# A change to a kernel

A Trainium2 kernel in raw Bass. Each change is traced through the code before it is run; then its result is given, and at the end why.

## The inputs

From the reference program:

~~~python
D_MODEL = 1024
BATCH = 1
SEQ = 1024
DEPTH = 1
DEC_BATCH = 8
DEC_SEQ = 4
PAST_LEN = 2048
PAGE_SIZE = 128
H_A = 8
DH_A = 64
W_A = H_A * DH_A
Q_BLOCK = 128
H_B = 8
DH_B = 64
W_B = H_B * DH_B
DECAY_LORA = 64
AAA_LORA = 64
GATE_LORA = 128
GN_EPS = 64e-5
N_GROUPS = 4
EXPERTS_PER_GROUP = 8
N_EXPERTS = N_GROUPS * EXPERTS_PER_GROUP
TOP_K_IN_GROUP = 2
D_EXPERT = 256
ROUTE_BLOCK = 256
NORM_EPS = 1e-6
FOX_COLS = 3 * W_A + H_A
RW_COLS = 3 * W_B + DECAY_LORA + AAA_LORA + GATE_LORA
GATE_COLS = 2 * D_MODEL
IN_COLS = FOX_COLS + RW_COLS + GATE_COLS
FOX_SPLITS = (W_A, 2 * W_A, 3 * W_A)
RW_SPLITS = (W_B, 2 * W_B, 3 * W_B, 3 * W_B + DECAY_LORA, 3 * W_B + DECAY_LORA + AAA_LORA)
kernel_name = "fox_rwkv7_hier_moe_step"
~~~

The reference program's inputs, by name, type and shape:

~~~text
x_prompt: float32 [1, 1024, 1024]
x_sample: float32 [8, 4, 1024]
cache_k: float32 [1, 160, 128, 8, 64]
cache_v: float32 [1, 160, 128, 8, 64]
cache_logf: float32 [1, 160, 128, 8]
page_table: int32 [8, 16]
state_wkv: float32 [1, 8, 8, 64, 64]
state_shift: float32 [1, 8, 1792]
norm_mix: float32 [1, 1024]
w_in: float32 [1, 1024, 5384]
b_f: float32 [1, 8]
mu_rw: float32 [1, 1792]
w0: float32 [1, 512]
w2: float32 [1, 64, 512]
a0: float32 [1, 512]
a2: float32 [1, 64, 512]
g2: float32 [1, 128, 512]
k_k: float32 [1, 512]
k_a: float32 [1, 512]
r_k: float32 [1, 8, 64]
lnx_w: float32 [1, 512]
lnx_b: float32 [1, 512]
p_a: float32 [1, 512, 1024]
p_b: float32 [1, 512, 1024]
w_o: float32 [1, 1024, 1024]
norm_ffn: float32 [1, 1024]
w_grp: float32 [1, 1024, 4]
w_exp: float32 [1, 1024, 32]
we_gate: float32 [1, 32, 1024, 256]
we_up: float32 [1, 32, 1024, 256]
we_down: float32 [1, 32, 256, 1024]
norm_final: float32 [1024]
~~~

## The kernel

This version passes the check below. Parts that the changes do not touch are left out, as marked.

~~~python
from contextlib import ExitStack, contextmanager
from itertools import accumulate
import numpy as np
import concourse.bass as bass
from concourse import mybir
P = 128
D = 1024
KD = D // P
SEQ, NB, TS = 1024, 8, 4
NS = NB * TS
NT = SEQ + NS
TT = SEQ // P
NTT = TT + 1
H, DH, W = 8, 64, 512
HP = H // 2
PAST, PAGE = 2048, 128
NPG = PAST // PAGE
NE, GR, EPG, DE = 32, 4, 8, 256
R = 96
EARLY = 2
FIN_ROWS = 224
RW = 3 * W + 64 + 64 + 128
FOX = 3 * W + H
C = 64
NCH = SEQ // C
GATE_N, GATE_RING = NT // 3, 3
SUB = 32
# ... lines 28 to 50 left out
X = mybir.AxisListType.X
# ... lines 52 to 54 left out
VEC_AT, _n = {}, 0
# ... lines 56 to 59 left out
def shape_constants():
# ... lines 61 to 71 left out
    row, key = np.arange(P), np.arange(NS)
# ... lines 73 to 90 left out
CONST_AT, _n = {}, 0
# ... lines 92 to 99 left out
        self.sem, self.n = sem, 0
    def done(self, ins):
        ins.then_inc(self.sem, 1)
        self.n = self.n + 1
# ... lines 104 to 108 left out
def build(nc, a, upto=99):
    with ExitStack() as ctx:
        e = Shared()
        e.nc, e.a, e.ctx = nc, a, ctx
        e.sems, spare = {}, []
        def sem(name):
            if name not in e.sems:
                e.sems[name] = spare.pop() if spare else nc.alloc_semaphore(name=name)
            return e.sems[name]
        e.sem = sem
        e.sb = lambda name, shape, dt=F32: ctx.enter_context(nc.sbuf_tensor(name, shape, dt))
# ... lines 120 to 127 left out
        e.ones = e.sb("ones", [P, SEQ])
# ... lines 129 to 139 left out
        e.gate_d = dram("gate_rows", (2 * KD + HP, P, NT))
# ... lines 141 to 151 left out
        for n, stage in enumerate(STAGES):
            if n <= upto:
                stage(e)
            if n + 1 < len(STAGES):
                done = list(e.sems.values())
                e.sems.clear()
                spare.extend(nc.alloc_semaphore(name=f"stage{n + 1}_{x}") for x in range(SEMAPHORES[n + 1]))
                nc.clear_and_free_semaphores(done)
@contextmanager
def memory(e):
    with ExitStack() as ctx:
        sb = lambda name, shape, dt=F32: ctx.enter_context(e.nc.sbuf_tensor(name, shape, dt))
        ps = lambda name, shape, dt=F32: ctx.enter_context(e.nc.psum_tensor(name, shape, dt))
# ... lines 165 to 182 left out
def stage_fox(e):
    nc, a, sem = e.nc, e.a, e.sem
    N3 = NT // 3
    st = e.steps["dve"]
# ... lines 187 to 215 left out
    with memory(e) as (sb, ps), nc.Block() as block:
# ... lines 217 to 219 left out
        table, index = sb("table", [P, NB * NPG], I32), sb("page_index", [P, NB * NPG], I32)
# ... lines 221 to 229 left out
        spare = v_tok[:].rearrange("p t n -> p (t n)")
# ... lines 231 to 254 left out
        early = [(e.oaT.rearrange("p h n -> p (h n)")[:, NT:NT + 6 * W].rearrange("p (i n) -> p i n", n=W), 6),
# ... lines 256 to 296 left out
        def _(sp):
# ... lines 298 to 327 left out
            for t in range(NTT):
# ... lines 329 to 334 left out
                if t == 5:
                    sp.wait_ge(c_stored, 16)
                    for s in range(2):
                        sp.dma_start(ckb[:, 0, s], e.c_rows[s:s + 1, :].to_broadcast([P, SEQ])).then_inc(ck_loaded[0], 16)
# ... lines 339 to 344 left out
            sp.dma_start(a["logf_out"][0:SEQ, :].rearrange("(t p) h -> p t h", p=P), logf_tok[:, 0:TT, :]).then_inc(stored, 16)
            sp.dma_start(a["logf_out"][SEQ:NT, :], logf_tok[0:NS, TT, :]).then_inc(stored, 16)
            sp.wait_ge(stored, 16 * (NTT + 2))
            for s in range(2):
                sp.dma_start(ckb[:, 1, s], e.c_rows[2 + s:3 + s, :].to_broadcast([P, SEQ])).then_inc(ck_loaded[1], 16)
# ... lines 350 to 358 left out
            for b, used in ((0, 30), (1, 30), (2, 31), (3, 31)):
                sp.wait_ge(pages_used, used)
                sp.dma_start(e.xnT[:, 2 * b:2 * b + 2], e.xn_d[:, 2 * b:2 * b + 2]).then_inc(e.xn_back[b], 16)
        @block.gpsimd
        def _(pool):
# ... lines 364 to 375 left out
            pool.dma_start(table[:], a["page_table"].to_broadcast([P, NB * NPG])).then_inc(table_loaded, 16)
# ... lines 377 to 384 left out
            pool.tensor_scalar(index[:], table[:], float(PAGE), e.c("token")[:, 0:1], ALU.mult, ALU.add).then_inc(index_set, 1)
# ... lines 386 to 406 left out
        def _(pe):
# ... lines 408 to 602 left out
            def values(g, n):
# ... lines 604 to 641 left out
        def _(act):
# ... lines 643 to 674 left out
            act.activation(ex, ex, ACT.Ln, bias=e.ones[0:H, 0:1]).then_inc(ln_ready, 1)
            for t in range(1, NTT):
                keep_values(t)
            def weigh(u, s):
                p, t = UNITS_A[u]
                n, at = (t + 1) * P, (2 * p + s) * TT + t
                act.wait_ge(biased, 2 * u + s + 1)
                act.activation(prob[:, u % 2, s, 0:n], prob[:, u % 2, s, 0:n], ACT.Exp, scale=-1.0,
                               bias=stat[:, u % 2, s, 0:1], accum_out=e.sums[:, at:at + 1]).then_inc(exped, 1)
# ... lines 684 to 693 left out
            for u in range(NU):
# ... lines 695 to 702 left out
                if u % TT == 1 and 1 <= u // TT < HP - 1:
                    p = u // TT + 1
                    act.wait_ge(biased, 2 * TT * (p - 1))
# ... lines 706 to 713 left out
        def _(dve):
            dve.memset(e.ones[:], 1.0).then_inc(ones_set, 1)
# ... lines 716 to 738 left out
            dve.tensor_copy(spread[0:NS, TT], rstd[0:NS, TT:NTT].to_broadcast([NS, P])).then_inc(spread_set, 1)
# ... lines 740 to 834 left out
            def keys(g, n):
# ... lines 836 to 848 left out
                if n == CHUNKS - 1:
# ... lines 850 to 856 left out
                    dve.tensor_reduce(stat_d[:, 9:10], stat_d[:, 0:9], X, ALU.min).then_inc(d_biased, 1)
            def values(g, n):
# ... lines 859 to 888 left out
def stage_rwkv_front(e):
    nc, a, sem = e.nc, e.a, e.sem
# ... lines 891 to 912 left out
    st = e.steps["dve"]
# ... lines 914 to 918 left out
    with memory(e) as (sb, ps), nc.Block() as block:
# ... lines 920 to 922 left out
        last = sb("shift_last", [P, 14, NB + 1])
        t0, t2, t3, t4 = (sb(f"rw_t{n}", [P, NT]) for n in (0, 2, 3, 4))
# ... lines 925 to 935 left out
        def _(sp):
# ... lines 937 to 949 left out
            for n in range(3, len(ORDER) + GATES // 2):
                sp.wait_ge(made, 2 * (n - 1))
                sp.dma_start(w[:, n % 2], a["w_in"][8 + ORDER[n] if n < len(ORDER) else 22 + n - len(ORDER)]).then_inc(w_loaded[n % 2], 16)
                if n < 3 + NTT:
                    sp.dma_start(e.y2_d.rearrange("(u p x) (h d) -> u p (x h) d", p=P, x=2, h=2)[n - 3],
                                 e.const[:, 0:512].unsqueeze(1).to_broadcast([P, 4, 512])).then_inc(y2_filled, 16)
# ... lines 956 to 963 left out
            def store_gate(h):
                j, at = h // 2, slice(h % 2 * HN, h % 2 * HN + HN)
                sp.wait_ge(gate_kept, h + 1)
                sp.dma_start(e.gate_d[j, :, at], (t3, t0)[j][:, at]).then_inc(gate_stored, 16)
# ... lines 968 to 976 left out
            sp.dma_start(a["shift_out"], last[:]).then_inc(stored, 16)
# ... lines 978 to 1055 left out
        def _(act):
            for u in range(NU):
# ... lines 1058 to 1064 left out
                if u in at_z:
# ... lines 1066 to 1069 left out
                    act.activation(quarters(t0[:]), banks, ACT.Sigmoid, bias=e.v("w0")[:, p:p + 1]).then_inc(sg, 1)
# ... lines 1071 to 1109 left out
        def _(dve):
            sums_turned.settle(dve)
            dve.reciprocal(over_sums[:], qp[0:H * TT, 0, 0:P]).then_inc(kept_sums, 1)
# ... lines 1113 to 1117 left out
            def shift(n, d):
# ... lines 1119 to 1122 left out
                dve.tensor_copy(last[:, j, 1:], u[:, SEQ + TS - 1:NT:TS]).then_inc(last_kept, 1)
# ... lines 1124 to 1132 left out
            spare = e.alpha[:, HP - 1], e.beta[:, HP - 1]
# ... lines 1134 to 1137 left out
            for p in range(HP):
# ... lines 1139 to 1157 left out
                dve.tensor_tensor(t1[:, m], t3[:, m], t0[:, m], ALU.subtract).then_inc(cum_ready, 1)
# ... lines 1159 to 1189 left out
def stage_rwkv_scan(e):
    nc, a, sem = e.nc, e.a, e.sem
# ... lines 1192 to 1203 left out
    with memory(e) as (sb, ps), nc.Block() as block:
# ... lines 1205 to 1208 left out
        state, grown = sb("state_t", [P, HP, C]), sb("state_grown", [P, HP, C])
# ... lines 1210 to 1213 left out
        blocks, spare = sb("t_blocks_sb", [P, SUB, SUB]), sb("t_spare", [P, SUB // 2, SUB])
# ... lines 1215 to 1234 left out
        def _(sp):
# ... lines 1236 to 1239 left out
            for n, (kind, x) in enumerate(UNITS):
                if n == len(UNITS) - 1:
                    sp.wait_ge(q["state_ready"], NCH + 1)
                    sp.dma_start(a["wkv_prompt"], state[:]).then_inc(stored, 16)
                sp.wait_ge(q["unit_kept"], n + 1)
                if n == last_gain:
                    sp.dma_start(e.mix_first, a["p_ab"][0, :, 0:HP]).then_inc(e.mix_first_loaded, 16)
                j, third = divmod(x, 3)
                row, r = (j if kind == "gate" else 2 * KD + j), n % GATE_RING
                sp.dma_start(e.gate_d[row, :, third * GATE_N:(third + 1) * GATE_N], gate[:, r]).then_inc(gate_stored[r], 16)
# ... lines 1250 to 1255 left out
        def _(pool):
# ... lines 1257 to 1264 left out
            def store_blocks(g):
# ... lines 1266 to 1269 left out
                for y in range(2):
                    pool.wait_ge(turned, 2 * g + y + 1)
                    for x, b, at in quarters:
                        pool.dma_start(to(1, x, b)[:, y * SUB // 2:(y + 1) * SUB // 2], spare[at]).then_inc(turned_stored, 16)
# ... lines 1274 to 1473 left out
        def _(dve):
            st = e.steps["dve"]
            dve.memset(state[:], 0.0).then_inc(q["state_ready"], 1)
            product = spare[:].rearrange("p i j -> p (i j)")
            def solve(g):
# ... lines 1479 to 1490 left out
                for y in range(2):
# ... lines 1492 to 1494 left out
                    dve.tensor_copy(spare[:], half).then_inc(turned, 1)
                    yield
            def mask_grams(c, b):
# ... lines 1498 to 1500 left out
                dve.tensor_tensor(rt[:, b].rearrange("p y k h n -> p (y k h) n"),
                                  grams_p[:].rearrange("p y k h x n -> p (y k h) x n")[:, :, 0],
                                  e.c("upper_diag").unsqueeze(1).to_broadcast([P, 8, C]), ALU.mult).then_inc(q["kept_g"], 1)
# ... lines 1504 to 1507 left out
            def new_state(c):
                dve.wait_ge(q["made_s"], c + 1)
                dve.tensor_tensor(by_class(grown[:]), by_class(state[:]), s_p, ALU.add).then_inc(q["state_add"], 1)
# ... lines 1511 to 1514 left out
            def centre(c):
                dve.wait_ge(q["made_o"], c + 1)
                dve.reduce_sum(stat[:, 0].rearrange("p (y h) -> p y h", y=2), o_p, X).then_inc(q["gn_sum"], 1)
# ... lines 1518 to 1523 left out
                dve.reduce_sum(stat[:, 1], sqr[:], X).then_inc(q["gn_var"], 1)
            def normalise(c):
# ... lines 1526 to 1528 left out
                dve.tensor_tensor(sqr[:], cent[:], stat[:, 3].unsqueeze(2).to_broadcast([P, HP, C]),
# ... lines 1530 to 1555 left out
def stage_mix(e):
    nc, a, sem = e.nc, e.a, e.sem
    st = e.steps["dve"]
    WA = 5
# ... lines 1560 to 1562 left out
    e.late = e.mix_mem.enter_context(nc.sbuf_tensor("late", [P, KD * (NT + D + GR + NE)], F32))
    e.mixedT = e.late[:, 0:KD * NT].rearrange("p (k n) -> p k n", k=KD)
    e.wo = e.late[:, KD * NT:KD * (NT + D)].rearrange("p (k n) -> p k n", k=KD)
    e.wr = e.late[:, KD * (NT + D):].rearrange("p (k n) -> p k n", k=KD)
    e.select = e.mix_mem.enter_context(nc.sbuf_tensor("select", [P, NS], F32))
    next_loaded, table_zero, gain_loaded, table_set = (sem("wo_loaded"), sem("table_zero"), sem("rs_gain_loaded"),
                                                       sem("table_set"))
    wa_loaded, wb_loaded = [sem(f"mix_wa_loaded{b}") for b in range(WA)], sem("mix_wb_loaded")
# ... lines 1571 to 1573 left out
    made, gated, summed, used = sem("mix_made"), sem("mix_gated"), sem("mix_summed"), sem("mix_used")
    ob_ready = sem("mix_ob_ready")
    state_loaded, state_done, stored = sem("rs_state_loaded"), sem("rs_state_done"), sem("rs_stored")
# ... lines 1577 to 1585 left out
    with memory(e) as (sb, ps), nc.Block() as block:
        wa, wb = sb("mix_wa", [P, WA, HP, P]), sb("mix_wb", [P, KD, HP, P])
        gate = sb("mix_gate", [P, 2, NT])
        gain = sb("rs_gain", [P, HP, NT])
        part = sb("mix_part", [P, 2, HN])
        parts = sb("mix_sample_parts", [P, 512])
        empty = sb("empty", [P, NE * e.CAP // P * 4], I32)
        spare = e.xnT.rearrange("p k n -> p (k n)")
        state = spare[:, 0:2048].rearrange("p (h b v) -> p h b v", h=HP, b=NB)
        uv_m = spare[:, 2048:4096].rearrange("p (h b v) -> p h b v", h=HP, b=NB)
        by_token = lambda x: spare[:, 4096 + 256 * x:4352 + 256 * x].rearrange("p (h v) -> p h v", h=HP)
        by_feature = lambda x: spare[:, 5120 + 128 * x:5248 + 128 * x].rearrange("p (h n) -> p h n", h=HP)
        xs, cur, uv, bg = (by_token(x) for x in range(4))
        rb, al, xt, oT, cent, sq, rstd = (by_feature(x) for x in range(7))
        gs = spare[:, 6192:6704].rearrange("p (r n) -> p r n", n=NS)
# ... lines 1601 to 1609 left out
        heads = [(p, s, slice(64 * s, 64 * s + 64)) for p in range(HP) for s in range(2)]
        low = lambda s: slice(64 * s, 64 * s + NS)
        high = lambda s: slice(64 * s + NS, 64 * s + 64)
# ... lines 1613 to 1635 stand in the diff
            sp.wait_ge(table_set, 16)
            sp.wait_ge(stored, 16)
        @block.gpsimd
# ... lines 1639 to 1641 left out
        def _(pe):
            def product(n, weights, src):
                if n >= NBK:
                    pe.wait_ge(used, n - NBK + 1)
# ... lines 1646 to 1660 left out
            def sum_parts(v):
                pe.wait_ge(select_set, 1)
                pe.wait_ge(parts_kept, v + 1)
                for j in range(HP):
                    mm = pe.matmul(sp_bank[:, v // 2, v % 2 * HP + j], parts[:, j * P:(j + 1) * P], e.select[:],
# ... lines 1666 to 1679 left out
            def from_states():
                pe.wait_ge(state_loaded, 16)
                for p in range(HP):
                    for b in range(NB):
                        at = slice(b * TS, b * TS + TS)
                        for s in range(2):
                            hs = slice(64 * s, 64 * s + 64)
                            pe.matmul(xo[hs, p, :, at], state[hs, p, b, :], e.sample[hs, p:p + 15:14, at],
# ... lines 1688 to 1724 left out
            for j in range(KD):
                if j:
                    pe.wait_ge(wa_loaded[j % WA], 16 * (j // WA + 1))
                else:
                    pe.wait_ge(e.mix_first_loaded, 16)
                if j == 3:
                    pe.wait_ge(wa_loaded[0], 16)
# ... lines 1732 to 1745 left out
            pe.wait_ge(wb_loaded, 16)
# ... lines 1747 to 1759 left out
        def _(act):
            def keep_parts(v):
# ... lines 1762 to 1764 left out
                act.copy(parts[:], parts_p[:]).then_inc(parts_kept, 1)
# ... lines 1766 to 1776 left out
        def _(dve):
# ... lines 1778 to 1805 left out
            def mask_uv():
                dve.wait_ge(u_ready, 8)
                dve.wait_ge(tok_kept, 3)
                for p in range(HP):
                    ins = dve.tensor_tensor(uv_m[:, p], uv[:, p].unsqueeze(1).to_broadcast([P, NB, DH]),
                                            e.c("seq").unsqueeze(2).to_broadcast([P, NB, DH]), ALU.mult)
# ... lines 1812 to 1816 left out
            def add_state(p):
                dve.wait_ge(s_made, p + 1)
                dve.tensor_tensor(state[:, p], state[:, p], (ba, bc)[p % 2][:].rearrange("p (b v) -> p b v", b=NB),
                                  ALU.add).then_inc(s_added, 1)
                dve.wait_ge(s_added, p + 1)
                dve.tensor_tensor(state[:, p], state[:, p], e.sample_decay[:, p].unsqueeze(2).to_broadcast([P, NB, DH]),
# ... lines 1823 to 1827 left out
            def finish():
                dve.wait_ge(root, 1)
                dve.wait_ge(gain_loaded, 16)
# ... lines 1831 to 1836 left out
                for p in range(HP):
                    ob = e.obT[:, p, SEQ:NT]
                    ins = dve.scalar_tensor_tensor(ob, ob, e.v("lnx_b")[:, p:p + 1], gain[:, p, SEQ:NT], ALU.add, ALU.mult)
                ins.then_inc(obs_ready, 1)
            def branch_a(n):
# ... lines 1842 to 1844 left out
                dve.tensor_tensor(e.mixedT[:, j, at:at + HN], gate[:, j % 2, at:at + HN], banks[n % NBK][:],
                                  ALU.mult).then_inc(used, 1)
            def branch_b(n):
# ... lines 1848 to 1853 left out
                dve.tensor_tensor(part[:, m % 2], gate[:, j % 2, at:at + HN], banks[n % NBK][:], ALU.mult).then_inc(used, 1)
                dve.wait_ge(used, n + 1)
# ... lines 1856 to 1860 left out
            for n in range(2 * KD):
                branch_a(n)
                if n in (4, 5, 6, 7):
                    p = n - 4
                    dve.wait_ge(gain_loaded, 16)
                    ob = e.obT[:, p, 0:SEQ]
                    dve.scalar_tensor_tensor(ob, ob, e.v("lnx_b")[:, p:p + 1], gain[:, p, 0:SEQ], ALU.add,
# ... lines 1868 to 1898 left out
            dve.wait_ge(summed, 2 * KD)
            st.then(dve, dve.tensor_tensor(ps_s, gs[:, KD:], sp_bank[:, 1], ALU.mult))
            st.then(dve, dve.tensor_tensor(mixed_s, mixed_s, ps_s, ALU.add))
# ... lines 1902 to 1911 stand in the diff
FINALS = tuple((HALF_ROWS * i, HALF_ROWS) for i in range(2 * (GR - 1))) + tuple(
    (at, P) for at in range(FIN_ROWS * (GR - 1), NT, P))
N_EARLY = 2 * (GR - 1)
BUFFER_OF = (0, 1, 2, 3, 4, 5, 0, 1, 6)
N_BUFFERS = 7
def stage_experts(e):
    nc, a, sem = e.nc, e.a, e.sem
    st = e.steps["dve"]
    NW, NG, TILES = 4, NE // 4, NE * R // P
    NL = NW - EARLY
    BATCHES = ((0, 4), (4, 7), (7, NTT))
# ... lines 1923 to 1926 left out
    x1_stored, h_turned, hT_ready, logits_made, logits_kept = (sem("x1_stored"), sem("h_turned"), sem("hT_ready"),
                                                              sem("logits_made"), sem("logits_kept"))
    r_exp_in, r_exped, r_exp2_in, r_exped2, m_ready, ranked = (sem("r_exp_in"), sem("r_exped"), sem("r_exp2_in"),
                                                              sem("r_exped2"), sem("r_m_ready"), sem("r_ranked"))
# ... lines 1931 to 1937 stand in the diff
    made_gu, silu, acted, a_turned, aT_ready = (sem(f"moe_{n}") for n in ("made_gu", "silu", "acted", "a_turned", "aT_ready"))
    made_y, y_ready = sem("moe_made_y"), sem("moe_y_ready")
    count_set, order_ready, ordered, final_loaded = (sem("count_set"), sem("order_ready"), sem("ordered"),
# ... lines 1941 to 1944 left out
    more = {n: sem(f"more_{n}") for n in ("ent gathered loaded turned hT_act hT_dve made_gu silu acted a_turned aT_ready "
                                          "made_y y_ready scattered go").split()}
    with memory(e) as (sb, ps), nc.Block() as block:
        wgu_early, wd_early = sb("wgu", [P, EARLY, KD, 2 * DE]), sb("wd", [P, EARLY, 2, D])
        wgu_late = e.late[:, 0:NL * KD * 2 * DE].rearrange("p (u k n) -> p u k n", u=NL, k=KD)
        wd_late = e.late[:, NL * KD * 2 * DE:NL * 6 * D].rearrange("p (u k n) -> p u k n", u=NL, k=2)
        wgu = [wgu_early[:, u] for u in range(EARLY)] + [wgu_late[:, u] for u in range(NL)]
        wd = [wd_early[:, u] for u in range(EARLY)] + [wd_late[:, u] for u in range(NL)]
        x = e.late[:, NL * 6 * D:(NL * 6 + NW) * D].rearrange("p (u n) -> p u n", u=NW)
        ent = sb("moe_ent", [P, TILES, 4], I32)
        wo, wr = e.wo, e.wr
        spare = e.obT[:].rearrange("p h n -> p (h n)")
        rhT = spare[:, 2 * D:4 * D].rearrange("p (b k n) -> p b k n", b=2, k=KD)
        y = spare[:, 0:NW * D].rearrange("p (u n) -> p u n", u=NW)
        junk = e.beside_x1[:, 0:D]
        first = e.beside_x1[:, D:2 * D].rearrange("p (c n) -> p c n", c=2)
        hT = e.beside_x1[:, 0:2 * D].rearrange("p (d k n) -> p d k n", d=2, k=KD)
        act_g, act = (e.beside_x1[:, 2 * D + b * 2 * DE:2 * D + (b + 1) * 2 * DE].rearrange("p (d n) -> p d n", d=2)
                      for b in range(2))
        over_x1 = e.x1.rearrange("p t d -> p (t d)")
        pairs_of = lambda v, n: [v[:, b * 2 * D:(b + 1) * 2 * D].rearrange("p (j d) -> p j d", j=2) for b in range(n)]
        fy = (pairs_of(over_x1, 4) + pairs_of(wgu_early[:, 0].rearrange("p k n -> p (k n)"), 2)
              + pairs_of(x.rearrange("p u n -> p (u n)"), 1))
        gain = over_x1[:, 8 * D:9 * D]
# ... lines 1969 to 1976 left out
        el, cand, o1, o2, both, tmp = (n9(n) for n in "el cand o1 o2 both tmp".split())
        prev = sb("r_prev", [P, NTT + 1, NE])
        s = sb("r_small", [P, 16, NTT])
# ... lines 1980 to 1989 stand in the diff
        hp = ps("h_p", [P, 2, 512])
        lp = ps("lg_p", [P, 512])
        rp = ps("rank_p", [P, 512])
        turned_p = hp[:].rearrange("p c (k n) -> p (c k) n", n=P)
        yp, gu, ap = xp[0], [xp[1][:, b] for b in range(2)], lp
        weight = lambda t: ent[:, t, 2:3].bitcast(F32)
        scale = lambda t: ent[:, t, 3:4].bitcast(F32)
# ... lines 1997 to 2000 left out
        def gather_rows(pool, out, token, done):
            pool.indirect_dma_start(out=out, out_offset=None, in_=e.x1_d, in_offset=bass.IndirectOffsetOnAxis(ap=token, axis=0),
                                    bounds_check=NTT * P - 1, oob_is_err=False).then_inc(done, 16)
        def scatter_rows(pool, src, row, done):
            pool.indirect_dma_start(out=e.y2_d, out_offset=bass.IndirectOffsetOnAxis(ap=row, axis=0), in_=src, in_offset=None,
# ... lines 2006 to 2040 left out
        def high_half(eng, d, n, done):
            gain_t = e.v("norm_ffn")[:, half:].unsqueeze(2).to_broadcast([P, half, n])
# ... lines 2043 to 2059 left out
        def _(sp):
# ... lines 2061 to 2063 left out
            sp.dma_start(first_rows[:], a["first_rows"]).then_inc(w_early, 16)
# ... lines 2065 to 2067 left out
            for t in range(NTT):
                sp.wait_ge(added, t + 1)
                sp.dma_start(e.x1_d[t * P:(t + 1) * P, :], e.x1[:, t]).then_inc(x1_stored, 16)
            for u in range(NL):
                sp.dma_start(wgu_late[:, u], a["we_gu"][EARLY + u]).then_inc(gu_loaded[EARLY + u], 16)
            for u in range(NL):
                sp.dma_start(wd_late[:, u], a["we_down"][EARLY + u]).then_inc(wd_loaded[EARLY + u], 16)
            table = e.table_d.rearrange("(g x c) k -> c x g k", x=4, c=e.CAP)
# ... lines 2076 to 2083 stand in the diff
                sp.dma_start(wgu[u], a["we_gu"][ex]).then_inc(gu_loaded[u], 16)
            def load_down(u, ex):
                sp.dma_start(wd[u], a["we_down"][ex]).then_inc(wd_loaded[u], 16)
            for g in range(1, NG):
# ... lines 2088 to 2093 left out
                if g == 1:
                    sp.wait_ge(ordered, 16 * NTT)
                    early = FIN_ROWS * (GR - 1)
                    sp.dma_start(fent[0:HALF_ROWS, 0:N_EARLY], e.order_d[0:early].rearrange("(i p) k -> p i k", p=HALF_ROWS)
                                 ).then_inc(final_loaded, 16)
                    sp.dma_start(fent[:, N_EARLY:], e.order_d[early:].rearrange("(i p) k -> p i k", p=P)).then_inc(final_loaded, 16)
                    sp.wait_ge(x1_stored, 16 * NTT)
                    sp.dma_start(gain, a["norm_final"].to_broadcast([P, D])).then_inc(final_loaded, 16)
# ... lines 2102 to 2107 left out
            def body(m, ex, r):
                sp.wait_ge(more["gathered"], 16 * m + 16)
# ... lines 2110 to 2112 left out
        @block.gpsimd
        def _(pool):
            for i, (t0, t1) in enumerate(BATCHES):
# ... lines 2116 to 2131 stand in the diff
            for t in range(NTT):
                pool.indirect_dma_start(out=e.order_d, out_offset=bass.IndirectOffsetOnAxis(ap=place_of[:, t:t + 1], axis=0),
# ... lines 2134 to 2145 left out
            for t in range(TILES):
# ... lines 2147 to 2161 left out
                scatter_rows(pool, y[:, t % NW], ent[:, t, 1:2], scattered[t % NW])
                if t + NW < TILES:
                    gather_rows(pool, x[:, t % NW], ent[:, t + NW, 0:1], gathered[t % NW])
# ... lines 2165 to 2173 left out
            def body(m, ex, r):
                pool.dma_start(more_ent[:], e.table_d[ds(ex * e.CAP + r * R, R), :]).then_inc(more["ent"], 16)
                pool.wait_ge(more["ent"], 16 * m + 16)
                pool.sem_inc(more["go"], 1)
                gather_rows(pool, x[0:R, 0], more_ent[:, 0:1], more["gathered"])
# ... lines 2179 to 2191 left out
        def _(pe):
            def out(t, part):
                if part == 0 and t >= 2:
                    pe.wait_ge(added, t - 1)
                for k in range(part * half, (part + 1) * half):
                    for c in range(2):
                        mm = pe.matmul(xp[t % 2][:, c], e.mixedT[:, k, (t - 1) * P:t * P], wo[:, k, c * 512:(c + 1) * 512],
# ... lines 2199 to 2201 left out
            def out_sample(part):
                for c in range(2):
                    if part == 0:
                        for k in range(KD):
                            at = slice(k % 4 * NS, k % 4 * NS + NS)
                            mm = pe.matmul(hp[at, c], e.mixedT[:, k, SEQ:NT], wo[:, k, c * 512:(c + 1) * 512],
                                           start=(k < 4), stop=(k >= 4))
                        mm.then_inc(first_made, 1)
                    else:
                        pe.wait_ge(first_kept[c], 1)
                        mm = pe.matmul(xp[0][0:NS, c], e.select[:], first[:, c], start=True, stop=True)
# ... lines 2213 to 2221 left out
            def logits(t):
# ... lines 2223 to 2225 left out
                for k in range(KD):
                    mm = pe.matmul(lp[:, 0:GR + NE], rhT[:, t % 2, k], wr[:, k], start=(k == 0), stop=(k == KD - 1))
                mm.then_inc(logits_made, 1)
            def rank(i):
                t0, t1 = BATCHES[i]
                at = slice(t0 * NE, t1 * NE)
                pe.wait_ge(m_ready, i + 1)
                pe.matmul(rp[:, at], e.c("before"), both[:, t0:t1].rearrange("p t e -> p (t e)"), start=True, stop=False)
                mm = pe.matmul(rp[:, at], e.ones[:, 0:P], prev[:, t0:t1].rearrange("p t e -> p (t e)"), start=False, stop=True)
                if t1 == NTT:
                    mm = pe.matmul(rp[:, 480:480 + NE], e.ones[:, 0:P], prev[:, NTT], start=True, stop=True)
# ... lines 2237 to 2251 stand in the diff
            out_sample(1)
            out(1, 1)
            turn_rows(0)
# ... lines 2255 to 2259 left out
            for t in range(2, NTT):
# ... lines 2261 to 2266 left out
                for i, (_, t1) in enumerate(BATCHES):
# ... lines 2268 to 2271 left out
            rank(len(BATCHES) - 1)
            first_entries(len(BATCHES) - 1)
            def turn(t):
                pe.wait_ge(gathered[t % NW], 16 * (t // NW + 1))
# ... lines 2276 to 2314 left out
            def body(m, ex, r):
                pe.wait_ge(more["gathered"], 16 * m + 16)
# ... lines 2317 to 2329 left out
        def _(act_e):
            def exps(i):
                t0, t1 = BATCHES[i]
                act_e.wait_ge(r_exp_in, i + 1)
                act_e.activation(gd[:, t0:t1], gd[:, t0:t1], ACT.Exp).then_inc(r_exped, 1)
                act_e.wait_ge(r_exp2_in, i + 1)
                act_e.activation(s[:, 8, t0:t1], s[:, 7, t0:t1], ACT.Exp).then_inc(r_exped2, 1)
# ... lines 2337 to 2348 left out
            act_e.activation(x.rearrange("p u (x n) -> p (u x) n", n=P), e.c("ident").unsqueeze(1).to_broadcast([P, NW * KD, P]),
                             ACT.Copy, scale=0.0).then_inc(x_zero, 1)
# ... lines 2351 to 2362 left out
            for t in range(TILES):
# ... lines 2364 to 2367 left out
                if t == 0:
                    act_e.wait_ge(first_ent, 2)
# ... lines 2370 to 2382 left out
        def _(dve):
# ... lines 2384 to 2390 left out
            st.done(dve.memset(nowhere[:, 0:2], NOWHERE / P))
            st.done(dve.memset(nowhere[:, 2:4], 0.0))
            do(dve.memset(prev[:, 0], 0.0))
            def add(t):
# ... lines 2395 to 2397 left out
                dve.tensor_tensor(e.x1[0:n, t], e.x1[0:n, t], xp[t % 2][0:n].rearrange("p c n -> p (c n)"),
                                  ALU.add).then_inc(added, 1)
            def norm(t):
                dve.wait_ge(h_turned, t + 1)
                dve.tensor_tensor(rhT[:, t % 2], turned_p, e.v("norm_ffn").unsqueeze(2).to_broadcast([P, KD, P]),
# ... lines 2403 to 2409 left out
            def choose_group(i):
                t0, t1 = BATCHES[i]
                n, b = t1 - t0, slice(t0, t1)
                G, E = lg[:, b, 0:GR], lg[:, b, GR:]
                w4 = lambda v: v.unsqueeze(2).to_broadcast([P, n, GR])
                by_group = lambda v: v.rearrange("p t (g k) -> p (t g) k", g=GR)
                wide = lambda v: v.rearrange("p t g -> p (t g)").unsqueeze(2).to_broadcast([P, n * GR, EPG])
                dve.wait_ge(logits_kept, t1)
                do(dve.reduce_max(s[:, 0, b], G, X))
                dve.tensor_tensor(gd[:, b], G, w4(s[:, 0, b]), ALU.subtract).then_inc(r_exp_in, 1)
                do(dve.tensor_tensor(eq[:, b], G, w4(s[:, 0, b]), ALU.is_equal))
                do(dve.scalar_tensor_tensor(eq[:, b], eq[:, b], -99.0, e.c("expert_id")[:, 0:GR].unsqueeze(1).to_broadcast([P, n, GR]),
                                            ALU.mult, ALU.add))
                do(dve.tensor_reduce(s[:, 1, b], eq[:, b], X, ALU.min))
# ... lines 2424 to 2426 left out
                do(dve.tensor_tensor(by_group(el[:, b]), by_group(el[:, b]), wide(ohg[:, b]), ALU.mult))
                do(dve.tensor_tensor(by_group(el[:, b]), by_group(el[:, b]), wide(bias4[:, b]), ALU.add))
            def first_largest(i, at, onehot):
                t0, t1 = BATCHES[i]
                n, b = t1 - t0, slice(t0, t1)
                w32 = lambda v: v.unsqueeze(2).to_broadcast([P, n, NE])
                do(dve.reduce_max(s[:, at, b], el[:, b], X))
                do(dve.tensor_tensor(cand[:, b], el[:, b], w32(s[:, at, b]), ALU.is_equal))
                do(dve.scalar_tensor_tensor(cand[:, b], cand[:, b], -99.0, e.c("expert_id").unsqueeze(1).to_broadcast([P, n, NE]),
                                            ALU.mult, ALU.add))
                do(dve.tensor_reduce(s[:, at + 1, b], cand[:, b], X, ALU.min))
                do(dve.tensor_tensor(onehot[:, b], cand[:, b], w32(s[:, at + 1, b]), ALU.is_equal))
            def choose_experts(i):
                t0, t1 = BATCHES[i]
                b = slice(t0, t1)
# ... lines 2442 to 2445 left out
                if t0 == 0:
# ... lines 2447 to 2450 left out
                for t in range(t0, t1):
                    do(dve.tensor_tensor(prev[:, t + 1], prev[:, t], both[:, t], ALU.add))
                dve.sem_inc(m_ready, 1)
            def weigh(i):
                b = slice(*BATCHES[i])
                dve.wait_ge(r_exped, i + 1)
                do(dve.reduce_sum(s[:, 2, b], gd[:, b], X))
                do(dve.reciprocal(s[:, 2, b], s[:, 2, b]))
                dve.wait_ge(r_exped2, i + 1)
                do(dve.tensor_scalar(s[:, 9, b], s[:, 8, b], 1.0, None, ALU.add))
                do(dve.reciprocal(s[:, 9, b], s[:, 9, b]))
                do(dve.scalar_tensor_tensor(s[:, 9, b], s[:, 9, b], 2.0, s[:, 2, b], ALU.mult, ALU.mult))
                do(dve.tensor_tensor(s[:, 10, b], s[:, 9, b], s[:, 8, b], ALU.mult))
                for j, at in enumerate((4, 6)):
                    st.done(dve.tensor_copy(values[:, b, j, 2], s[:, 9 + j, b]))
                    st.done(dve.tensor_copy(values[:, b, j, 3], stat[:, 2, b]))
                    do(dve.tensor_scalar(s[:, at, b], s[:, at, b], 99.0, float(e.CAP), ALU.add, ALU.mult))
            def place(i):
                t0, t1 = BATCHES[i]
                b, first_tile = slice(t0, t1), slice(0, 1)
                rank = rp[:, t0 * NE:t1 * NE].rearrange("p (t e) -> p t e", t=t1 - t0)
# ... lines 2472 to 2474 left out
                else:
                    dve.wait_ge(ent_made, i)
                for j, (o, at) in enumerate(((o1, 4), (o2, 6))):
                    do(dve.tensor_tensor(tmp[:, b], o[:, b], rank, ALU.mult))
                    do(dve.reduce_sum(s[:, 11 + j, b], tmp[:, b], X))
                    do(dve.tensor_tensor(s[:, 11 + j, b], s[:, 11 + j, b], s[:, at, b], ALU.add))
# ... lines 2481 to 2499 stand in the diff
                do(dve.reduce_sum(in_group, total[:, 0:NE].rearrange("p (g k) -> p g k", g=GR), X))
                do(dve.tensor_scalar(in_group, in_group, 0.5, None, ALU.mult))
                do(dve.tensor_tensor_scan(upto, e.ones[:, 0:GR], in_group, 0.0, ALU.mult, ALU.add))
                st.done(dve.tensor_tensor(begin, upto, in_group, ALU.subtract))
                do(dve.tensor_tensor(total[:, NE:NE + GR - 1], e.c("early_rows"), upto[:, 0:GR - 1], ALU.subtract))
                do(dve.reduce_max(total[:, NE + GR - 1:], total[:, 0:NE + GR - 1], X))
                dve.tensor_copy(e.count[:], total[0:1, NE + GR - 1:]).then_inc(count_set, 1)
                do(dve.reduce_sum(gd[:].rearrange("p t g -> p (t g)"), rp[:, 0:NTT * NE].rearrange("p (q k) -> p q k", k=EPG), X))
                do(dve.scalar_tensor_tensor(gd[:], gd[:], 0.5, begin.unsqueeze(1).to_broadcast([P, NTT, GR]), ALU.mult, ALU.add))
                do(dve.tensor_tensor(gd[:], gd[:], ohg[:], ALU.mult))
                do(dve.reduce_sum(s[:, 15], gd[:], X))
# ... lines 2511 to 2513 left out
            dve.tensor_copy(first[:, 0], hp[:, 0]).then_inc(first_kept[0], 1)
            add(0)
            for t in range(NTT):
# ... lines 2517 to 2523 stand in the diff
                if t + 1 < NTT:
                    add(t + 1)
                keep_logits(t)
# ... lines 2527 to 2537 stand in the diff
                dve.wait_ge(turned, t + 1)
                after(dve, made_gu, t - 1)
# ... lines 2540 to 2552 left out
            def finish(i, b, roots, inverses, outs, k):
# ... lines 2554 to 2557 left out
                dve.scalar_tensor_tensor(fy[b][0:n, 1], fy[b][0:n, 0], fstat[0:n, 2, i:i + 1], gain[0:n], ALU.mult,
# ... lines 2559 to 2562 left out
            for t in range(TILES):
# ... lines 2564 to 2572 left out
                if t == 0:
                    dve.wait_ge(first_ent, 2)
# ... lines 2575 to 2609 left out
SEMAPHORES = (100, 33, 44, 44, 102)
STAGES = [stage_fox, stage_rwkv_front, stage_rwkv_scan,
          stage_mix, stage_experts]
def layout(inputs):
    f = {n: np.asarray(v) for n, v in inputs.items()}
    a = {}
    prompt, sample = f["x_prompt"].reshape(SEQ, D), f["x_sample"].reshape(NS, D)
    a["x"] = np.concatenate([sample, np.zeros((P - NS, D), np.float32), prompt])
# ... lines 2618 to 2622 left out
    wf = np.zeros((KD, P, NS), np.float32)
    wf[:, :, :H] = w[:, 3 * W:FOX].reshape(KD, P, H)
    a["w_f"] = np.ascontiguousarray(wf.transpose(1, 0, 2))
    vec = np.zeros((P, NVEC), np.float32)
    for name, n in VEC_FIELDS:
        src = f[{"mu": "mu_rw"}.get(name, name)].reshape(-1)
        at = VEC_AT[name][0]
# ... lines 2630 to 2667 left out
def kernel(**inputs):
# ... lines 2669 to 2680 left out
    state = o["wkv_prompt"].reshape(2, DH, HP, DH).transpose(2, 0, 3, 1).reshape(1, 1, H, DH, DH)
# ... lines 2682 to 2686 left out
~~~

## The check

Each version is built for the chip and then run in the instruction-level simulator with its race detector on. The run must end, and the outputs must be finite and agree with the reference within bounds. A version can fail by a data race, a semaphore race, a deadlock, NaN or inf, wrong values, a read of memory that it has not written, or a refusal by the build. The simulator fills memory that was never written with NaN and refuses most reads of bytes that still belong to an earlier tile.

## Change 1, to the kernel above

~~~diff
--- before.py
+++ after.py
@@ -1613,23 +1613,32 @@
         flat = lambda x: x.rearrange("p h n -> p (h n)")
         @block.sync
         def _(sp):
-            for r in range(2 * KD):
-                j, g = r % KD, r // KD
-                if r >= 2:
-                    sp.wait_ge(used, 2 * (r - 1))
-                if g == 0:
-                    sp.dma_start(wa[:, r % WA], a["p_ab"][j, :, 0:HP]).then_inc(wa_loaded[r % WA], 16)
+            def load_a(j):
+                sp.dma_start(wa[:, j % WA], a["p_ab"][j, :, 0:HP]).then_inc(wa_loaded[j % WA], 16)
+            def load_gate(r):
                 sp.dma_start(gate[:, r % 2], e.gate_d[r]).then_inc(g_loaded[r % 2], 16)
-                if r == 1:
-                    sp.dma_start(state, a["state"]).then_inc(state_loaded, 16)
-                    sp.dma_start(gain[:], e.gate_d[2 * KD:].rearrange("h p n -> p h n")).then_inc(gain_loaded, 16)
-                    sp.dma_start(wb[:], a["p_ab"][:, :, HP:].rearrange("j p k n -> p j k n")).then_inc(wb_loaded, 16)
-                if r == 2:
-                    sp.dma_start(e.wo[:], a["w_o"].rearrange("(k p) n -> p k n", p=P)).then_inc(next_loaded, 16)
-                    sp.dma_start(e.wr[:], a["w_route"]).then_inc(next_loaded, 16)
+            load_gate(0)
+            load_a(1)
+            load_gate(1)
+            load_a(2)
+            sp.dma_start(state, a["state"]).then_inc(state_loaded, 16)
+            load_a(3)
+            sp.dma_start(gain[:], e.gate_d[2 * KD:].rearrange("h p n -> p h n")).then_inc(gain_loaded, 16)
+            load_a(0)
+            load_a(4)
+            for r in range(2, 2 * KD):
+                sp.wait_ge(used, 2 * (r - 1))
+                if WA <= r < KD:
+                    load_a(r)
+                load_gate(r)
                 if r == 3:
                     sp.wait_ge(table_zero, 1)
                     sp.dma_start(e.table_d.rearrange("(p n) c -> p (n c)", p=P), empty[:]).then_inc(table_set, 16)
+                if r == 5:
+                    sp.dma_start(wb[:], a["p_ab"][:, :, HP:].rearrange("j p k n -> p j k n")).then_inc(wb_loaded, 16)
+                if r == KD:
+                    sp.dma_start(e.wo[:], a["w_o"].rearrange("(k p) n -> p k n", p=P)).then_inc(next_loaded, 16)
+                    sp.dma_start(e.wr[:], a["w_route"]).then_inc(next_loaded, 16)
             sp.wait_ge(state_done, HP)
             sp.dma_start(a["wkv_sample"], state).then_inc(stored, 16)
             sp.wait_ge(next_loaded, 32)
@@ -1902,10 +1911,10 @@
 ENTRIES = ((0, 0, R, 0, 0), (0, 96, 32, 1, 0), (1, 0, 64, 1, 32), (1, 64, 64, 2, 0), (2, 0, 32, 2, 64), (2, 32, R, 3, 0))
 PIECES = (((0, 32, 0), (32, 32, 0), (64, 32, 0), (96, 32, 1)), ((0, 64, 1), (64, 64, 2)),
           ((0, 32, 2), (32, 32, 3), (64, 32, 3), (96, 32, 3)))
-FIRST_ROWS = np.zeros((P, 2 * P), np.float32)
+FIRST_ROWS = np.zeros((P, P), np.float32)
 for _t, _at, _n, _x, _row in ENTRIES:
-    if _t < 2:
-        FIRST_ROWS[:, _t * P + _at:_t * P + _at + _n] = _x * NT + _row + np.arange(_n)
+    if _t < 1:
+        FIRST_ROWS[:, _at:_at + _n] = _x * NT + _row + np.arange(_n)
 NOWHERE, MADE_AT = 4096, 288
 MORE = ((0, 32, 0), (32, 32, 0), (64, 32, 0))
 HALF_ROWS = FIN_ROWS // 2
@@ -1931,7 +1940,7 @@
     ent_ready, entered, w_early, x_zero = sem("ent_ready"), sem("entered"), sem("moe_w_early"), sem("moe_x_zero")
     picked, ent_made, first_ent = sem("rows_picked"), sem("first_ent_made"), sem("first_ent")
     first_made, first_kept = sem("wo_first_made"), [sem(f"wo_first_kept{c}") for c in range(2)]
-    ent_third, ent_later = sem("ent_third_loaded"), sem("ent_later_loaded")
+    ent_second, ent_later = sem("ent_second_loaded"), sem("ent_later_loaded")
     gu_loaded, wd_loaded = ([sem(f"{n}_loaded{b}") for b in range(NW)] for n in ("gu", "wd"))
     gathered, scattered = ([sem(f"moe_{n}{b}") for b in range(NW)] for n in ("gathered", "scattered"))
     turned, hT_act, hT_dve = (sem(f"moe_{n}") for n in ("turned", "hT_act", "hT_dve"))
@@ -1980,10 +1989,10 @@
         slot = sb("slot", [P, NTT, 2], I32)
         place_of = sb("sorted_place", [P, NTT], I32)
         rent = sb("ent", [P, NTT, 2, 4], I32)
-        first_rows = sb("first_rows", [P, 2 * P])
+        first_rows = sb("first_rows", [P, P])
         values, nowhere = sb("ent_values", [P, NTT, 2, 4]), sb("ent_nowhere", [P, 4])
-        first_sum = sb("first_ent_sum", [P, 2, 4])
-        hot = spare[:, 0:2 * D].rearrange("p (j t n) -> p j t n", j=2, t=4)
+        first_sum = sb("first_ent_sum", [P, 4])
+        hot = spare[:, 0:D].rearrange("p (j t n) -> p j t n", j=2, t=4)
         total = sb("r_total", [P, NE + GR])
         groups = sb("r_groups", [P, 3, GR])
         xp = [ps(f"x1_p{b}", [P, 2, 512]) for b in range(2)]
@@ -2076,8 +2085,11 @@
             by_group = ent[:].rearrange("p (g i) k -> p g i k", i=3)
             sp.wait_ge(entered, 16 * 2 * NTT)
             for i, at, n, x4, row in ENTRIES:
+                if i == 1:
+                    sp.dma_start(by_group[at:at + n, 0, i, :], table[row:row + n, x4, 0]).then_inc(ent_second, 16)
+            for i, at, n, x4, row in ENTRIES:
                 if i == 2:
-                    sp.dma_start(by_group[at:at + n, 0, i, :], table[row:row + n, x4, 0]).then_inc(ent_third, 16)
+                    sp.dma_start(by_group[at:at + n, 0, i, :], table[row:row + n, x4, 0]).then_inc(ent_later, 16)
             for i, at, n, x4, row in ENTRIES:
                 sp.dma_start(by_group[at:at + n, 1:, i, :], table[row:row + n, x4, 1:]).then_inc(ent_later, 16)
             def load_gate_up(u, ex):
@@ -2116,16 +2128,17 @@
                 pool.wait_ge(ent_ready, i + 1)
                 for t in range(t0, t1):
                     for j in range(2):
+                        if t == TT - 1 and j == 1:
+                            pool.wait_ge(x1_stored, 16 * NTT)
+                            pool.wait_ge(x_zero, 1)
+                            pool.wait_ge(first_ent, 1)
+                            gather_rows(pool, x[:, 0], ent[:, 0, 0:1], gathered[0])
                         pool.indirect_dma_start(out=e.table_d, out_offset=bass.IndirectOffsetOnAxis(ap=slot[:, t, j:j + 1], axis=0),
                                                 in_=rent[:, t, j], in_offset=None, bounds_check=NE * e.CAP - 1,
                                                 oob_is_err=False).then_inc(entered, 16)
-            pool.wait_ge(x1_stored, 16 * NTT)
-            pool.wait_ge(x_zero, 1)
-            pool.wait_ge(first_ent, 1)
-            for t in range(2):
-                gather_rows(pool, x[:, t], ent[:, t, 0:1], gathered[t])
-            pool.wait_ge(ent_third, 32)
-            pool.wait_ge(ent_later, 16 * len(ENTRIES))
+            pool.wait_ge(ent_second, 32)
+            gather_rows(pool, x[:, 1], ent[:, 1, 0:1], gathered[1])
+            pool.wait_ge(ent_later, 16 * 2 + 16 * len(ENTRIES))
             for t in range(2, NW):
                 gather_rows(pool, x[:, t], ent[:, t, 0:1], gathered[t])
             pool.wait_ge(order_ready, 1)
@@ -2237,15 +2250,15 @@
                 mm.then_inc(ranked, 1)
             def first_entries(i):
                 t0, t1 = BATCHES[i]
-                pe.wait_ge(picked, 2 * i + 2)
-                for u in range(2):
-                    at = rp[:, MADE_AT + 4 * (2 * i + u):MADE_AT + 4 * (2 * i + u) + 4]
-                    if i == 0:
-                        pe.matmul(at, e.ones[:, 0:P], nowhere[:], start=True, stop=False)
+                last = t1 == NTT
+                at = xp[0][:, 0, 0:4] if last else rp[:, MADE_AT + 4 * i:MADE_AT + 4 * i + 4]
+                if i == 0:
+                    pe.matmul(at, e.ones[:, 0:P], nowhere[:], start=True, stop=False)
+                for j in range(2):
+                    pe.wait_ge(picked, 2 * i + 1 + (j if last else 1))
                     for t in range(t0, t1):
-                        for j in range(2):
-                            mm = pe.matmul(at, hot[:, j, t - t0, u * P:(u + 1) * P], values[:, t, j],
-                                           start=(i > 0 and t == t0 and j == 0), stop=(t == t1 - 1 and j == 1))
+                        mm = pe.matmul(at, hot[:, j, t - t0], values[:, t, j],
+                                       start=(i > 0 and t == t0 and j == 0), stop=(t == t1 - 1 and j == 1))
                 mm.then_inc(ent_made, 1)
             out_sample(0)
             out(1, 0)
@@ -2481,19 +2494,23 @@
                     if t0 == 0:
                         do(dve.scalar_tensor_tensor(s[:, 11 + j, first_tile], s[:, 11 + j, first_tile], e.c("is_sample"),
                                                     e.c("beyond"), ALU.mult, ALU.add))
-                    dve.tensor_tensor(hot[:, j, 0:t1 - t0], first_rows[:].unsqueeze(1).to_broadcast([P, t1 - t0, 2 * P]),
-                                      s[:, 11 + j, b].unsqueeze(2).to_broadcast([P, t1 - t0, 2 * P]),
+                    dve.tensor_tensor(hot[:, j, 0:t1 - t0], first_rows[:].unsqueeze(1).to_broadcast([P, t1 - t0, P]),
+                                      s[:, 11 + j, b].unsqueeze(2).to_broadcast([P, t1 - t0, P]),
                                       ALU.is_equal).then_inc(picked, 1)
                     st.done(dve.tensor_copy(slot[:, b, j], s[:, 11 + j, b]))
                     st.done(dve.tensor_copy(rent[:, b, j, 2:4].bitcast(F32), values[:, b, j, 2:4]))
                 st.settle(dve)
                 dve.sem_inc(ent_ready, 1)
+            def add_entries():
+                early = len(BATCHES) - 1
+                dve.wait_ge(ent_made, early)
+                parts = rp[:, MADE_AT:MADE_AT + 4 * early].rearrange("p (i x) -> p x i", i=early)
+                st.done(dve.reduce_sum(first_sum[:], parts, X))
             def keep_entries():
                 dve.wait_ge(ent_made, len(BATCHES))
-                parts = rp[:, MADE_AT:MADE_AT + 8 * len(BATCHES)].rearrange("p (i x) -> p x i", i=len(BATCHES))
-                do(dve.reduce_sum(first_sum[:].rearrange("p u k -> p (u k)"), parts, X))
-                dve.tensor_copy(ent[:, 0:2, 0:2], first_sum[:, :, 0:2]).then_inc(first_ent, 1)
-                dve.tensor_copy(ent[:, 0:2, 2:4].bitcast(F32), first_sum[:, :, 2:4]).then_inc(first_ent, 1)
+                do(dve.tensor_tensor(first_sum[:], first_sum[:], xp[0][:, 0, 0:4], ALU.add))
+                dve.tensor_copy(ent[:, 0, 0:2], first_sum[:, 0:2]).then_inc(first_ent, 1)
+                dve.tensor_copy(ent[:, 0, 2:4].bitcast(F32), first_sum[:, 2:4]).then_inc(first_ent, 1)
             def sort_tokens():
                 in_group, upto, begin = (groups[:, n] for n in range(3))
                 do(dve.tensor_copy(total[:, 0:NE], rp[:, 480:480 + NE]))
@@ -2517,7 +2534,6 @@
                 norm(t)
                 for i, (_, t1) in enumerate(BATCHES):
                     if t == t1 + 1:
-                        weigh(i)
                         place(i)
                     if t == t1:
                         choose_experts(i)
@@ -2527,11 +2543,14 @@
                 for i, (_, t1) in enumerate(BATCHES):
                     if t == t1 - 1 < NTT - 1:
                         choose_group(i)
+                    if t == t1:
+                        weigh(i)
             end = len(BATCHES) - 1
             choose_group(end)
             choose_experts(end)
             weigh(end)
             place(end)
+            add_entries()
             keep_entries()
             sort_tokens()
             def high(t):
~~~

### Trace

1. Diff, hunk by hunk.
 - stage_mix sync: `wa` slots 1, 2, 3, 0, 4 load up front. `wb` moves to r == 5 and `wo`/`wr` to r == 8.
 - FIRST_ROWS shrinks to [P, P], entries with `_t < 1`.
 - Semaphore `ent_third` becomes `ent_second`, one for one.
 - `first_rows` [P, P], `first_sum` [P, 4], `hot` = spare[:, 0:D].
 - Sync: the i == 1 entries increment `ent_second`; the i == 2 entries now count in `ent_later`.
 - Pool: the gather of tile 0 moves into the third batch, and the gather of tile 1 follows `ent_second`.
 - PE first_entries: one 4-column output, in `xp[0]` for the last batch; the `nowhere` matmul precedes the wait on `picked`.
 - DVE: narrower `hot`, new `add_entries`, `keep_entries` split; `weigh(i)` moves from t == t1+1 to the end of t == t1.

2. Mix loads. Does the PE's `wa_loaded` count still fit? Slot 0 gets load_a(0) (16) and load_a(5) (32). PE at j == 3 waits 16 on slot 0, and at j = 5 waits 16*(5//5+1) = 32. load_a(5) is issued after `used` >= 8, so branch_a(7) of j = 3 is done, and PE has already passed the 16 wait. The two increments are separated. Slot 1 gets j = 1, then j = 6 after `used` >= 10. load_gate(2) waits `used` >= 2, which frees slot 0 of `gate`; load_gate(15) waits 28. Closed.

3. Late `wb` and `wo`. `wb` is issued after `used` >= 8, and PE asks `pe.wait_ge(wb_loaded, 16)` after the j loop, whose products do not need `wb` in the printed lines. `wo` is issued after `used` >= 14, and the tail waits `next_loaded` 32. No cycle appears.

4. Entries from the table. ENTRIES holds two rows each for i = 0, 1, 2. `ent_second` reaches 32 and Pool waits 32. `ent_later` gets 2 + 6 DMAs = 128; Pool waits 32 + 96 = 128. Does anyone read ent[:, 1] before it lands? Pool gathers tile 1 after the 32. PE's `turn` waits `gathered[1]`, and the scale and weight readers follow `turned`. Ordered.

5. Gather inside the batch loop, at t = 7, j = 1. It waits `first_ent` 1, from DVE keep_entries, which needs `ent_made` 3 from PE and `picked` 6. None of these depends on `entered`; SP's x1 stores come before its wait on `entered`. No deadlock. Tile 0's token columns are written by the copy that makes `first_ent` 1.

6. Shapes. hot: 2*4*128 = 1024 = D. `first_rows` broadcasts to [P, n, 128] with n at most 4. The matmul takes hot[:, j, t-t0] as [P, 128] against values [P, 4], giving [P, 4]. `parts` is 8 columns seen as [P, 4, 2], reduced to [P, 4]. Legal.

7. `xp[0]` reused by the last batch. add(8) reads xp[0] (8 % 2 = 0). PE writes it after `picked` >= 5, from place(2), later in DVE order and after many settled instructions. The j = 0 matmuls run while DVE reads `rp` for j = 1, which is another bank. `yp` = xp[0] is next written after the gather of tile 0, which waits `first_ent`, and so after DVE's read. Closed.

8. The `nowhere` matmul, i = 0. It writes bank `rp` and now sits before `pe.wait_ge(picked, 2)`. DVE's place(0) reads `rank` from the same bank and quadrants once rank(0) is done. The Trainium skill's PSUM page says a TensorE write and a VectorE read of one bank and quadrant at once is a collision even at disjoint columns. Is there another wait between rank(0) and first_entries(0) that follows place(0)? The PE loop lines that would show it are left out, so this stays possible and undecided.

9. `weigh(i)` earlier. At t = 4, choose_experts(0) has run and keep_logits(4) has followed. weigh(0) waits `r_exped` and `r_exped2`. The only DVE work it overtakes is norm(5). ACT's place for exps is left out; nothing printed makes ACT depend on norm(5). `s[:, 4]` and `s[:, 6]` are still scaled before place(0). No fault seen.

10. `add_entries` then `keep_entries`, neighbours on DVE. The first ends
`st.done(dve.reduce_sum(first_sum[:], parts, X))`.
The second runs `dve.wait_ge(ent_made, len(BATCHES))`, then
`do(dve.tensor_tensor(first_sum[:], first_sum[:], xp[0][:, 0, 0:4], ALU.add))`.
Does `st.done` wait? Its printed body is `ins.then_inc(self.sem, 1)` and `self.n = self.n + 1`: it only increments. Could `do` wait first? Its argument is built before `do` is entered, so the tensor_tensor is already issued; any wait in `do` comes afterwards.

11. Does the `ent_made` wait order the pair? `ent_made` 3 comes from PE after `picked` 6, and `picked` 6 was raised inside place(2), before reduce_sum. PE never looks at the reduce. So nothing carries its completion to the add. The old code wrapped the reduce in `do`, with its copies following. The Trainium skill's VectorE page states that the DRAIN between two DVE instructions does not make a same-engine read-after-write safe without a semaphore. Elsewhere the kernel follows this, as in `dve.wait_ge(s_added, p + 1)` between two DVE instructions on `state`. Here `first_sum` is written, then read and rewritten by the very next DVE instruction with no wait between that covers the write.

12. Other `st.done` uses: the `values` copies in weigh are followed by `do` before place reads them; the slot and rent copies are settled before `ent_ready`. Only `first_sum` lacks this.

13. Weighing. The `first_sum` read-after-write holds on every schedule from printed lines. The `nowhere` matmul's bank overlap with place(0) would be met earlier, but rests on unseen lines; it is the same class of fault. Counts, shapes and slot reuse close. The forecast is a race report, most likely on `first_sum` between the reduce and the add.

Verdict before the run: it fails with a data race (chance of passing: 8 in 100).

### Result

The version failed with a data race.

~~~text
RaceCondition: Single-core race (core 0)
READ(first_ent_sum) without proper synchronization with prior op WRITE(first_ent_sum) which is DVE instruction #1186, but this READ is only synchronized with DVE instructions through #1185.
Prior Instruction I-15443 : DVE TensorReduce wait:S[stage4_77]>=2 out=[dt.float32@first_ent_sum_set:[[4, 128], [1, 4]]] in=[dt.float32@rank_p_set+288:[[512, 128], [1, 4], [4, 2]]] op=AluOpType.add axis=AxisListType.X  update:S[dve_steps]++1
Current Instruction I-15445 : DVE TensorTensor wait:S[stage4_77]>=3 out=[dt.float32@first_ent_sum_set:[[4, 128], [1, 4]]] in=[dt.float32@first_ent_sum_set:[[4, 128], [1, 4]], dt.float32@x1_p0_set:[[1024, 128], [1, 4]]] op=AluOpType.add  update:S[dve_steps]++1
~~~

## Trying a fix

Steps 10 and 11 found it: DVE instruction #1186, I-15443, is the `reduce_sum` in `add_entries`, and I-15445 is the add in `keep_entries`, synchronized only through #1185. A repair can wait for the reduce's `dve_steps` increment; `do` at the reduce supplies that.

~~~diff
--- before.py
+++ after.py
@@ -2506,5 +2506,5 @@
                 dve.wait_ge(ent_made, early)
                 parts = rp[:, MADE_AT:MADE_AT + 4 * early].rearrange("p (i x) -> p x i", i=early)
-                st.done(dve.reduce_sum(first_sum[:], parts, X))
+                do(dve.reduce_sum(first_sum[:], parts, X))
             def keep_entries():
                 dve.wait_ge(ent_made, len(BATCHES))
~~~

With `do`, DVE likely waits for the reduce before the add, as the neighbouring `do` chains rely on. The count on `dve_steps` stays the same, no space is added, and PE does not depend on that wait. The other printed `st.done` results are settled before use. The remaining risk is a fault hidden later, such as in the gathers; the overlap of step 8 was not what the run reported. A pass is likely. Chance of passing: 86 in 100.

The patched version passed the check.

The run confirms that `do` at the reduce closes the race; the patched version was not run on a chip. The patch cures the fault and keeps the rest of the change. DVE gives up only the chance to reach the `ent_made` wait before the reduce ends; `st.settle(dve)` after that wait in `keep_entries` is another place to mend. That `do` and `st.settle` wait rests on their unprinted bodies; the pass agrees for `do`, and the other place was not tried. PE does depend on the new wait later, through `first_ent` and the gather of tile 0; but nothing that the reduce waits for depends on it, so no cycle forms.

## Why change 1 failed

The deciding rule is on the Trainium skill's VectorE page: the DRAIN between two DVE instructions does not make a read after a write safe, and a semaphore wait for the write does.

Before the change the reduce stood inside `do`, and the copies that read `first_sum` came after it.

By that page a chip can read stale values here, hence wrong token rows and weights; not run.

The trace in hindsight. The forecast was right, and for the reported pair. Steps 10 and 11 decided it, and both hold.

Step 8 rested on left-out PE lines. Its `nowhere` matmul is unchanged in the patched version, so the check reports no collision there; the chip is not settled by that. Step 9 left ACT's order open, and the patched version passes with the earlier `weigh`.

To carry over. When a change lets one DVE instruction's result be read by a later DVE instruction, check that a wait or an explicit drain between them covers that write; a wait on another engine's semaphore counts only if that engine, before its increment, had passed a wait that covers the write, directly or through other engines.
